# A change to a kernel

A Trainium2 kernel in raw Bass. Each change is traced through the code before it is run; then its result is given, and at the end why.

## The inputs

From the reference program:

~~~python
D_MODEL = 1024
BATCH = 1
SEQ = 256
DEPTH = 2
DEC_BATCH = 8
DEC_SEQ = 4
PAST_LEN = 1024
PAGE_SIZE = 128
N_A_LAYERS = DEPTH // 2
N_B_LAYERS = DEPTH - N_A_LAYERS
D_RNN = D_MODEL
LRU_HEADS = 8
LRU_BW = D_RNN // LRU_HEADS
CONV_W = 4
LRU_C = 8.0
N_HEADS = 16
QK_NOPE = 64
QK_ROPE = 32
V_HEAD = 64
KV_LORA = 256
Q_LORA = 512
ROPE_THETA = 10000.0
SOFTMAX_SCALE = (QK_NOPE + QK_ROPE) ** -0.5
Q_BLOCK = 128
PEER_HEADS = 8
PEER_KEYS = 128
PEER_EXPERTS = PEER_KEYS * PEER_KEYS
PEER_DK = 256
PEER_TOPK = 16
PEER_BLOCK = 256
RMS_EPS = 1e-6
NEG_INF = -1e30
kernel_name = 'yoco_rglru_mla_peer_step'
~~~

The reference program's inputs, by name, type and shape:

~~~text
x_prompt: float32 [1, 256, 1024]
x_sample: float32 [8, 4, 1024]
cache_ckv: float32 [80, 128, 256]
cache_krope: float32 [80, 128, 32]
page_table: int32 [8, 8]
state_h: float32 [8, 1, 1024]
state_conv: float32 [8, 1, 3, 1024]
ln_mix: float32 [2, 1024]
ln_ffn: float32 [2, 1024]
ln_final: float32 [1024]
lru_w_in: float32 [1, 1024, 2048]
lru_conv_w: float32 [1, 4, 1024]
lru_conv_b: float32 [1, 1024]
lru_gate_a_w: float32 [1, 8, 128, 128]
lru_gate_a_b: float32 [1, 1024]
lru_gate_x_w: float32 [1, 8, 128, 128]
lru_gate_x_b: float32 [1, 1024]
lru_lambda: float32 [1, 1024]
lru_w_out: float32 [1, 1024, 1024]
kv_norm: float32 [1024]
w_dkv: float32 [1024, 256]
ckv_norm: float32 [256]
w_kr: float32 [1024, 32]
w_uk: float32 [256, 16, 64]
w_uv: float32 [256, 16, 64]
mla_w_dq: float32 [1, 1024, 512]
mla_q_norm: float32 [1, 512]
mla_w_uq: float32 [1, 512, 1536]
mla_w_o: float32 [1, 1024, 1024]
peer_w_q: float32 [2, 1024, 2048]
peer_subkeys: float32 [2, 8, 2, 128, 128]
peer_u: float32 [2, 16384, 1024]
peer_v: float32 [2, 16384, 1024]
~~~

## The kernel

This version passes the check below. Parts that the changes do not touch are left out, as marked.

~~~python
from contextlib import ExitStack
import numpy as np
import concourse.bass as bass
from concourse import mybir
F32 = mybir.dt.float32
F32R = mybir.dt.float32r
U32 = mybir.dt.uint32
I32 = mybir.dt.int32
ALU = mybir.AluOpType
ACT = mybir.ActivationFunctionType
AX_X = mybir.AxisListType.X
P = 128
D = 1024
DC = D // P
SEQ, DB, DS = 256, 8, 4
NSAMP = DB * DS
TOK = SEQ + NSAMP
# ... lines 18 to 21 left out
HIST = CONV - 1
HEADS, NOPE, ROPE, VH = 16, 64, 32, 64
LAT, QLORA = 256, 512
LC, QC = LAT // P, QLORA // P
SCALE = float(NOPE + ROPE) ** -0.5
PH, KEYS, TOPK = 8, 128, 16
EPS = 1e-6
# ... lines 29 to 40 left out
TILE = 1024
HALF = TILE // 2
PHASES = [("w_x", 8), ("w_gate", 8), ("w_out", 8), ("wq0", 16), ("u0", 128), ("v0", 128),
          ("kv", 4), ("w_dq", 4), ("w_uq", 8), ("w_o", 8), ("wq1", 16), ("u1", 128), ("v1", 128)]
FIRST = {}
# ... lines 46 to 58 left out
CW = XBW - HIST
X_LOADS = 4
GATE_LAG = 2
SCW = SEQ + DB * (1 + DS)
G_MIX0, G_FFN0, G_MIX1, G_FFN1, G_FIN, G_KV, G_CKV, G_Q = 0, 8, 16, 24, 32, 40, 48, 50
NGAIN = 54
C_W, C_B, C_GA, C_GX, C_LAM = 0, 32, 40, 48, 56
NLRU = 64
class Steps:
    def __init__(self, eng, sem):
        self.eng, self.sem, self.n = eng, sem, 0
    def __call__(self, ins):
        self.n += 1
        ins.then_inc(self.sem, 1)
        self.eng.wait_ge(self.sem, self.n)
def build(nc, a, o):
    with ExitStack() as ctx:
        BASE = (nc.sbuf_base + 63) // 64 * 64
        HBW = P * SEQ
        NX = HBW
        R0 = NX + 4 * TILE
        RAW = R0 + 4608
        HL = RAW + SLOTS * TILE
        KON = HL + 4 * TILE
        def at(name, word, shape, dt=F32):
            return nc.alloc_sbuf_tensor_at(name, shape, dt, offset=BASE + 4 * word)
        def sem(name):
            return ctx.enter_context(nc.semaphore(name))
        raw = [at(f"raw{s}", RAW + s * TILE, [P, TILE]) for s in range(SLOTS)]
        hi = [at(f"hi{s}", HL + s * TILE, [P, HALF], F32R) for s in range(4)]
        lo = [at(f"lo{s}", HL + s * TILE + HALF, [P, HALF], F32R) for s in range(4)]
        X = at("X", KON, [P, DC, TOK])
# ... lines 91 to 94 left out
        SA = at("SA", KON + 3136, [P, SLOT_STEPS])
        sel = at("sel", KON + 3168, [P, NSAMP])
        ident = at("ident", KON + 3200, [P, P])
        iota = at("iota", KON + 3328, [P, P])
        gains = at("gains", KON + 3456, [P, NGAIN])
        assert BASE + 4 * (KON + 3512 + 32) <= nc.sbuf_usable_end
        SQ = at("SQ", HL, [P, DC, TOK])
# ... lines 102 to 107 stand in the diff
        RVF = at("RVF", NX + 2720, [P, TOK])
        XB = at("XB", 0, [P, DC, XBW])
        XC = at("XC", 2520, [P, DC, XBW])
        RG = at("RG", 5040, [P, DC, XBW])
        IG = at("IG", 7560, [P, DC, XBW])
        T1 = at("T1", 10080, [P, DC, XBW])
        T2 = at("T2", 12600, [P, DC, XBW])
        LA = at("LA", 15120, [P, DC, SCW])
        LB = at("LB", 17488, [P, DC, SCW])
# ... lines 117 to 126 left out
        CV = at("CV", 31656, [P, DC, (1 + DB) * HIST])
        HB = at("HB", 0, [P, P, SEQ])
        XR = at("XR", NX, [P, D])
        ACC = at("ACC", NX, [P, D])
        XREP = at("XREP", NX + D, [P, DC * P])
        rows = [at(f"rows{b}", w, [P, D]) for b, w in enumerate((NX + D, NX + 2 * D, R0 + 2 * D, R0 + 3 * D))]
# ... lines 133 to 140 left out
        S = at("S", 24288, [P, 36, KEYS])
# ... lines 142 to 154 left out
        JT = at("JT", KON + 2560, [P, SEQ])
        GT = at("GT", KON + 2816, [P, SEQ])
        EU = at("EU", NX + D, [P, SEQ], U32)
        IU = at("IU", NX + D + SEQ, [P, SEQ], U32)
        JU = at("JU", NX + D + 2 * SEQ, [P, SEQ], U32)
        ohi = [at(f"ohi{b}", NX + D + 512 * b, [P, 4, P]) for b in range(2)]
        ohj = [at(f"ohj{b}", NX + 2 * D + 512 * b, [P, 4, P]) for b in range(2)]
        WH = [at(f"WH{b}", NX + 3 * D + SEQ * b, [P, SEQ], F32R) for b in range(2)]
        WL = [at(f"WL{b}", NX + 3 * D + 2 * SEQ + SEQ * b, [P, SEQ], F32R) for b in range(2)]
        LOWX = [at(f"LOWX{b}", NX + 3 * D + SEQ * b, [P, SEQ]) for b in range(2)]
        YT = at("YT", R0, [P, 2, D])
        GROW = at("GROW", R0, [P, D])
        XTS = at("XTS", R0 + D, [NSAMP, D])
        XT = at("XT", KON, [P, 2, D])
# ... lines 169 to 172 left out
        XM = at("XM", M0, [P, DC, TOK])
        AO = at("AO", M0, [P, DC, TOK])
        CT = at("CT", M0 + 2304, [P, LC, TOK])
        KR = at("KR", M0 + 2880, [P, TOK])
        KT = at("KT", M0 + 3168, [P, TOK])
        CN = at("CN", M0 + 3168, [NSAMP, LAT])
        M1 = M0 + 3456
        CQ = at("CQ", M1, [P, QC, TOK])
        CQN = at("CQN", M1 + 1152, [P, QC, TOK])
        CR = at("CR", M1 + 1152, [P, LC, TOK])
        QLS = at("QLS", M1, [P, LC, DB, HEADS * DS])
        QR = at("QR", M0, [ROPE, 2, HEADS, NSAMP])
        M2 = M1 + 2304
        QN = at("QN", M2, [P, HEADS // 2, TOK])
        QRC = at("QRC", M2 + 2304, [P, HEADS // 2, TOK])
        OL = at("OL", M1 + 1024, [P, LC, HEADS, NSAMP])
        M3 = M2 + 4608
        wuk = at("wuk", M3, [P, HEADS // 2, LAT])
        wukn = at("wukn", M3 + 2048, [P, LC, HEADS * NOPE])
        wuv = at("wuv", M3 + 4096, [P, LC, HEADS * VH])
        PS = [at(f"PS{b}", M3 + 1056 * b, [P, PAST + NSAMP]) for b in range(2)]
        PTS = at("PTS", M3 + 2112, [P, NPAGES + 1, P])
# ... lines 195 to 201 stand in the diff
        sstat = at("sstat", KON + 3512, [P, 2, 4, 4])
        smask = at("smask", M4 + 4224, [P, DB // 2, NSAMP])
        pages = at("pages", M4 + 4160, [1, DB * NPAGES], I32)
        assert M4 + 4480 <= RAW
        PP = [at(f"PP{b}", HL + 512 * b, [P, 512]) for b in range(4)]
        PT = [at(f"PT{b}", HL + 2048 + 512 * b, [P, 512]) for b in range(4)]
        COS = at("COS", KON + 2304, [P, TOK])
        SIN = at("SIN", KON + 2592, [P, TOK])
        QROT = at("QROT", KON + 2880, [P, TOK])
        causal = at("causal", M4 + 4352, [P, P])
        ps = [ctx.enter_context(nc.psum_tensor(f"ps{b}", [P, 512], F32)) for b in range(8)]
# ... lines 213 to 218 left out
        raw_full = [sem(f"raw_full{s}") for s in range(SLOTS)]
        x_in = [sem(f"x_in{k}") for k in range(X_LOADS)]
        gains_in, const_in, lam_in, lru_in, sk_in, mla_in, out_dma = map(sem, (
            "gains_in", "const_in", "lam_in", "lru_in", "sk_in", "mla_in", "out_dma"))
        sum_ready, gate_done, gate_act = map(sem, ("sum_ready", "gate_done", "gate_act"))
        page_in = [sem(f"page_in{x}") for x in range(4)]
        table_in = sem("table_in")
        os_ready = sem("os_ready")
        proj_done, proj_evac = sem("proj_done"), sem("proj_evac")
        sq_ready, ones_ready, ss_done, ms_ready, sqrt_ready, xn_ready, x_ready = map(sem, (
            "sq_ready", "ones_ready", "ss_done", "ms_ready", "sqrt_ready", "xn_ready", "x_ready"))
        act_step, dve_step, pool_step = sem("act_step"), sem("dve_step"), sem("pool_step")
        sp_act, sp_dve = sem("sp_act"), sem("sp_dve")
        hist_ready, xc_ready, z_ready, at_ready, m2_ready, m_ready, y_ready, st_ready = map(sem, (
            "hist_ready", "xc_ready", "z_ready", "at_ready", "m2_ready", "m_ready", "y_ready", "st_ready"))
        s_done, s_evac, xh_ready, xl_ready = map(sem, ("s_done", "s_evac", "xh_ready", "xl_ready"))
        xg_ready, xgh_ready, xgl_ready = map(sem, ("xg_ready", "xgh_ready", "xgl_ready"))
        hi_ready, lo_ready, mm_done, h_evac = map(sem, ("hi_ready", "lo_ready", "mm_done", "h_evac"))
        topk_done, tr_done, ex_ready, gt_ready, gates_done = map(sem, (
            "topk_done", "tr_done", "ex_ready", "gt_ready", "gates_done"))
        xrep_ready, se_ready, row_used, act_done, sa_ready = map(sem, (
            "xrep_ready", "se_ready", "row_used", "act_done", "sa_ready"))
        row_in = [sem(f"row_in{b}") for b in range(ROW_BUFS)]
        yt_act, yt_dve, y_turned = sem("yt_act"), sem("yt_dve"), sem("y_turned")
        oh_ready, g_done, g_used, h_late, one_ready = map(sem, (
            "oh_ready", "g_done", "g_used", "h_late", "one_ready"))
        kr_ready, ct_ready, cnt_done, cn_ready, qr_ready, qr_in = map(sem, (
            "kr_ready", "ct_ready", "cnt_done", "cn_ready", "qr_ready", "qr_in"))
        sc_done, nm_ready, p_exp, p_ready, pt_done, pt_ready, pv_done, ol_ready = map(sem, (
            "sc_done", "nm_ready", "p_exp", "p_ready", "pt_done", "pt_ready", "pv_done", "ol_ready"))
        gate_ready = sem("gate_ready")
# ... lines 250 to 255 stand in the diff
        ys_done, zs_ready, zs_sum, zs_ms, zs_root, ys_fin = map(sem, (
            "ys_done", "zs_ready", "zs_sum", "zs_ms", "zs_root", "ys_fin"))
        z_added, z_sum, z_ms, z_root = map(sem, ("z_added", "z_sum", "z_ms", "z_root"))
        PLAIN, EVAC = {}, {}
        n = 0
        for name, k in [("w_x", 8), ("w_gate", 8), ("w_out", 8), ("kv", 4), ("w_dq", 4),
                        ("w_uq", 8), ("q_lat", 4), ("v_up", 1), ("w_o", 8)]:
            PLAIN[name] = n
            EVAC[name] = n - COUNT["kv"] if "kv" in PLAIN and name != "kv" else n
            n += k
        def last_use(phase, k):
            if phase in SPLIT:
                return lo_ready, SPLIT[phase] + 2 * k + 2
            return proj_done, PLAIN[phase] + k + 1
# ... lines 270 to 273 left out
        def _(sp):
            for k in range(X_LOADS):
                part = slice(k * DC // X_LOADS, (k + 1) * DC // X_LOADS)
                sp.dma_start(X[:, part, :], a["x"][:, part, :]).then_inc(x_in[k], 16)
            def load(t, s):
                src = a["stream"][t] if isinstance(t, int) else \
                    a["stream"][bass.ds(t, 1)].rearrange("a p f -> (a p) f")
                sp.dma_start(raw[s][:], src).then_inc(raw_full[s], 16)
            before = None
            for phase, count in PHASES:
                t0 = FIRST[phase]
                def load_pages(b):
# ... lines 286 to 290 left out
                    for j, number in enumerate(numbers):
                        page = a["pool"][bass.ds(number, 1)].rearrange("a p f -> (a p) f")
                        sp.dma_start(pg[x][:, j, :], page).then_inc(page_in[x], 16)
                if phase == "w_dq":
# ... lines 295 to 319 left out
                sp.wait_ge(y_fin, k + 1)
                cols = slice(half * 512, (half + 1) * 512)
                sp.dma_start(o["y"][:, nb, cols], XT[:, nb, cols]).then_inc(out_dma, 16)
            sp.wait_ge(out_dma, 16 * 9)
        @block.tensor
        def _(pe):
            def full(phase, i, s):
# ... lines 327 to 333 stand in the diff
                mm = pe.matmul(ps[7][:, 0:TOK], one[:], sq[:, c, :], start=c == 0, stop=last)
                if last:
                    mm.then_inc(ss_done, 1)
            def norm(k):
                for c in range(N_CHUNKS[k]):
                    norm_chunk(k, c)
            def add_and_norm(phase, xin, come, k):
                project(phase, xin, come=come, follow=lambda t: norm_chunk(k, t - 2) if t >= 2 else None)
                norm_chunk(k, DC - 2)
                norm_chunk(k, DC - 1)
            def project(phase, xin, chunks=DC, come=None, follow=None):
                def tile(i, s):
                    full(phase, i, s)
                    p = EVAC[phase] + s
                    if not isinstance(i, int) or i * SLOTS + p - 3 > 0:
                        pe.wait_ge(proj_evac, i * SLOTS + p - 3)
                    for c in range(chunks):
                        if come is not None and isinstance(i, int) and s == 0:
                            pe.wait_ge(come[0], come[1] + c + 1)
                        mm = pe.matmul(ps[s][:, 0:TOK], raw[s][:, c * P:(c + 1) * P], xin[:, c, :],
                                       start=c == 0, stop=c == chunks - 1)
                    mm.then_inc(proj_done, 1)
                    if follow:
                        follow(i * SLOTS + s)
                for s in range(SLOTS):
                    tile(0, s)
                if COUNT[phase] > SLOTS:
                    with pe.Fori(1, COUNT[phase] // SLOTS) as i:
                        for s in range(SLOTS):
                            tile(i, s)
            def experts(l):
# ... lines 365 to 468 left out
                def v_tile(i, s, first, last):
                    for half in range(2):
# ... lines 471 to 474 left out
                        for nb in range(2):
                            t = slice(nb * P, (nb + 1) * P)
                            for n, (w, x) in enumerate(((WH, hi), (WL, hi), (WH, lo))):
                                mm = pe.matmul(ps[4 + 2 * half + nb][:], w[s % 2][:, t], x[k % 4][:],
                                               start=first and n == 0, stop=last and n == 2, skip_group_check=True)
                        mm.then_inc(mm_done, 1)
                def turn_x(nb):
                    for half in range(2):
                        for c in range(4):
                            mm = pe.transpose(ps[2 * nb + half][:, c * P:(c + 1) * P],
                                              X[:, 4 * half + c, nb * P:(nb + 1) * P], ident[:])
# ... lines 486 to 488 left out
                if l == 1:
                    pe.wait_ge(h_late, LATE * 2)
                    for half in range(2):
                        for c in range(4):
                            mm = pe.transpose(ps[half][0:NSAMP, c * P:(c + 1) * P], X[:, 4 * half + c, SEQ:TOK], ident[:])
# ... lines 494 to 516 left out
                for k, c in enumerate(CHUNK_ORDER):
# ... lines 518 to 520 left out
                    if k == DC - 1:
                        pe.wait_ge(x_ready, DC * l + 1)
# ... lines 523 to 527 left out
            def mixer_tile(phase, t):
                full(phase, t // SLOTS, t % SLOTS)
                p = EVAC[phase] + t
                if p >= SLOTS:
                    pe.wait_ge(proj_evac, p - 3)
                for c in range(DC):
                    if phase == "w_x" and t == 0:
                        pe.wait_ge(xn_ready, XN_MIX0 + c + 1)
                    mm = pe.matmul(ps[t % SLOTS][:, 0:TOK], raw[t % SLOTS][:, c * P:(c + 1) * P], XN[:, c, :],
                                   start=c == 0, stop=c == DC - 1)
                mm.then_inc(proj_done, 1)
# ... lines 539 to 545 left out
            for t in range(2 * DC):
                mixer_tile(("w_x", "w_gate")[t // DC], t % DC)
                if t == 0:
                    pe.wait_ge(ones_ready, 1)
                    pe.wait_ge(sum_ready, 1)
                    pe.matmul(ps[7][:, 0:TOK], ones[:], SQ[:, 0, :], start=True, stop=True).then_inc(ss_done, 1)
                if t == GATE_LAG:
                    pe.wait_ge(lru_in, 16)
                if GATE_LAG <= t <= DC:
                    gate_pair(t - GATE_LAG)
                if t == DC:
                    gate_pair(DC - 1)
# ... lines 558 to 574 stand in the diff
            mm.then_inc(cnt_done, 1)
            norm(4)
            pe.wait_ge(mla_in, 16 * MLA_LOADS)
# ... lines 578 to 583 stand in the diff
                                   start=c == 0, stop=c == LC - 1)
                mm.then_inc(k_done, 1)
            pe.wait_ge(proj_evac, EVAC["w_dq"] + 4)
            for kb in range(2):
                for half in range(2):
                    for c in range(LC):
                        mm = pe.matmul(ps[2 * kb + half][:], CT[:, c, kb * P:(kb + 1) * P],
                                       wuv[:, c, half * 512:(half + 1) * 512], start=c == 0, stop=c == LC - 1)
                    mm.then_inc(vv_done, 1)
            pe.wait_ge(xn_ready, XN_Q + QC)
            pe.wait_ge(cn_ready, 1)
            pe.wait_ge(k_evac, HEADS // 2)
            for t in range(8):
                i, s = divmod(t, SLOTS)
                full("w_uq", i, s)
                pe.wait_ge(proj_evac, EVAC["w_uq"] + (t - 3 if t < 4 else 4))
                if t < 4:
                    pe.wait_ge(vv_evac, t + 1)
                for half in range(2):
                    for c in range(QC):
                        mm = pe.matmul(ps[s + 4 * half][:, 0:TOK], raw[s][:, (half * QC + c) * P:(half * QC + c + 1) * P],
                                       CQN[:, c, :], start=c == 0, stop=c == QC - 1)
                mm.then_inc(proj_done, 1)
            pe.wait_ge(proj_evac, EVAC["q_lat"])
            for c in range(LC):
                for h in range(HEADS):
# ... lines 610 to 612 left out
                    if h >= HEADS - 2:
                        mm.then_inc(proj_done, 1)
            pe.wait_ge(proj_evac, EVAC["q_lat"] + 4)
            def d_scores(d):
# ... lines 617 to 620 left out
                for i in range(ns):
# ... lines 622 to 625 left out
                    for par in range(2):
                        h, out = heads[par][i], ps[2 * (d % 2) + par][:, i * kk:(i + 1) * kk]
                        r = slice(NOPE * (h % 2), NOPE * (h % 2) + NOPE)
                        mm = pe.matmul(out, QRC[r, h // 2, q], KR[r, 0:kk], start=False, stop=True)
# ... lines 630 to 653 left out
            def s_scores(j):
# ... lines 655 to 661 left out
                def queries(b):
                    return [QLS[:, c, b, :] for c in range(LC)] + [QRP[:, b, :]]
                for half in range(2):
                    p4 = slice(4 * half, 4 * half + 4)
                    for k in range(3):
                        for par in range(2):
                            b = 2 * j + par
                            t = pg[b % 4]
                            keys = t[:, p4, LAT + k * PAGE:LAT + (k + 1) * PAGE] if k < LC else t[0:ROPE, p4, 2 * LAT:]
                            pe.matmul(ps[bk + half][64 * par:64 * par + 64, :], queries(b)[k], keys,
                                      start=k == 0, stop=k == 2)
                keys = [CT[:, c, SEQ:TOK] for c in range(LC)] + [KR[0:ROPE, SEQ:TOK]]
# ... lines 674 to 742 left out
            mm.then_inc(proj_done, 1)
            pe.wait_ge(ao_ready, DUOS)
            pe.wait_ge(proj_evac, EVAC["w_o"])
# ... lines 746 to 748 left out
        def _(act):
            link = Steps(act, act_step)
            def square(k, src, came, meanwhile=None, order=None):
                for c in range(N_CHUNKS[k]):
                    came(c)
                    act.activation(SQ[:, c, :], src[:, order[c] if order else c, :], ACT.Square)\
                        .then_inc(sq_ready, 1)
                if meanwhile:
                    meanwhile()
                act.wait_ge(ms_ready, k + 1)
                act.activation(RV[:], RV[:], ACT.Sqrt).then_inc(sqrt_ready, 1)
            def evacuate(phase, write):
                def tile(i, s):
                    act.wait_ge(proj_done, i * SLOTS + PLAIN[phase] + s + 1)
                    write(i * SLOTS + s, s).then_inc(proj_evac, 1)
                with act.Fori(0, COUNT[phase] // SLOTS) as i:
                    for s in range(SLOTS):
                        tile(i, s)
            def at_chunk(t, k):
                return t[:, bass.ds(k, 1), :].rearrange("p a n -> p (a n)")
            def experts(l):
# ... lines 770 to 780 left out
                for c in range(DC):
                    act.wait_ge(proj_evac, added + c + 1)
                    act.activation(SQF[:, c, :], X[:, c, :], ACT.Square).then_inc(sq_ready, 1)
                    act.wait_ge(xg_ready, DC * l + c + 1)
                    act.activation(XGH[:, c, :], XP[:, c, :], ACT.Copy).then_inc(xgh_ready, 1)
# ... lines 786 to 789 left out
                act.wait_ge(ms_ready, kn + 1)
                act.activation(RVF[:], RVF[:], ACT.Sqrt).then_inc(sqrt_ready, 1)
                split(0, 2, wq)
                split(0, 3, wq)
                for t in range(SLOTS, COUNT[wq]):
                    split(t // SLOTS, t % SLOTS, wq)
                    if t - SLOTS < DC:
                        c = t - SLOTS
                        act.wait_ge(xn_ready, (XN_FFN0, XN_FFN1)[l] + c + 1)
                        act.activation(XH[:, c, :], XP[:, c, :], ACT.Copy).then_inc(xh_ready, 1)
# ... lines 800 to 808 left out
                for unit in range(S_UNITS):
                    k = S_UNITS * l + unit
                    act.wait_ge(s_done, k + 1)
                    if unit < 2:
                        act.activation(XR[:, unit * 512:(unit + 1) * 512], ps[4 + k % 4][:], ACT.Copy).then_inc(s_evac, 1)
                    else:
                        dst = 32 if unit == 2 else 4 * (unit - 3)
                        act.activation(S[:, dst:dst + 4, :], ps[4 + k % 4][:].rearrange("p (q k) -> p q k", q=4),
                                       ACT.Copy).then_inc(s_evac, 1)
# ... lines 818 to 830 left out
                def low_x(i, s, first=False):
# ... lines 832 to 834 left out
                    act.activation(LOWX[s % 2][:], ps[s % SLOTS][:, SEQ:], ACT.Copy).then_inc(lowx_ready, 1)
# ... lines 836 to 873 left out
                else:
                    act.dma_start(GROW[:], a["gfin"]).then_inc(grow_in, 16)
                    for t in range(SLOTS, 4 * SLOTS):
                        v_tile(t // SLOTS, t % SLOTS)
                        if t in (5, 6):
                            act.wait_ge(xts_done, 1)
                            act.activation(XTS[:, (t - 5) * 512:(t - 4) * 512], ps[t - 5][0:NSAMP, :], ACT.Copy)\
                                .then_inc(xts_ready, 1)
                        if t >= 12:
                            nb, half = divmod(t - 12, 2)
                            act.wait_ge(xt_done, 2)
                            act.activation(XT[:, nb, half * 512:(half + 1) * 512], ps[2 * nb + half][:], ACT.Copy)\
# ... lines 886 to 909 left out
                for half in (1, 0):
                    act.activation(YT[:, 0, half * 512:(half + 1) * 512], ps[4 + 2 * half][:], ACT.Copy).then_inc(yt_act, 1)
            act.dma_start(gains[:], a["gains"]).then_inc(gains_in, 16)
# ... lines 913 to 923 left out
            square(0, X, lambda c: act.wait_ge(x_in[c * X_LOADS // DC], 16), decay)
            for k in range(2 * DC):
                c = k // 2
                dst, bias = ((RG, C_GA), (IG, C_GX))[k % 2]
                act.wait_ge(gate_done, k + 1)
                act.activation(dst[:, c, 0:CW], ps[4 + k % 3][:, 0:CW], ACT.Sigmoid,
# ... lines 930 to 939 left out
            for c in range(DC):
                act.wait_ge(proj_evac, EVAC["w_gate"] + c + 1)
# ... lines 942 to 944 left out
            act.dma_start(o["conv"], CV[:]).then_inc(out_dma, 16)
            act.wait_ge(out_dma, 32)
            experts(0)
            def load_mla():
                act.dma_start(pages[:], a["pages"]).then_inc(table_in, 16)
                for t, name in ((COS, "cos"), (SIN, "sin"), (QROT, "qrot"), (causal, "causal"), (wukn, "wukn"), (wuv, "wuv"),
# ... lines 951 to 968 stand in the diff
            for t in range(HEADS // 2):
                act.wait_ge(k_done, t + 1)
                act.activation(KN[:, t, :], ps[5 + t % 2][:, 0:SEQ], ACT.Copy).then_inc(k_evac, 1)
            act.wait_ge(qr_ready, 1)
            for q in range(4):
                par, part = divmod(q, 2)
                act.dma_start(QR[:].rearrange("r a (i h) n -> r a h i n", h=2)[:, part, par],
                              QRC[ROPE * q:ROPE * (q + 1), :, SEQ:TOK]).then_inc(qr_in, 16)
            for t in range(4):
                act.wait_ge(proj_done, PLAIN["w_uq"] + 4 + t + 1)
                act.activation(QN[:, 2 * t, :], ps[t][:, 0:TOK], ACT.Copy)
                act.activation(QN[:, 2 * t + 1, :], ps[4 + t][:, 0:TOK], ACT.Copy).then_inc(proj_evac, 1)
            for p in range(4):
                c, par = divmod(p, 2)
                act.wait_ge(proj_done, PLAIN["q_lat"] + p + 1)
                act.activation(QLS[:, c].rearrange("p b (i h t) -> p h i b t", h=2, t=DS)[:, par],
                               ps[p][:, 0:SEQ].rearrange("p (i b t) -> p i b t", b=DB, t=DS), ACT.Copy)\
                    .then_inc(proj_evac, 1)
            def d_exp(d):
# ... lines 988 to 992 left out
                for par in range(2):
                    x = 2 * (d % 2) + par
                    for i in range(ns):
                        ins = act.activation(PP[x][:, i * kk:(i + 1) * kk], ps[x][:, i * kk:(i + 1) * kk], ACT.Exp,
                                             bias=stat[:, d % 2, 1, 4 * par + i:4 * par + i + 1], scale=SCALE,
                                             accum_out=stat[:, d % 2, 2, 4 * par + i:4 * par + i + 1])
                    ins.then_inc(p_exp, 1)
            def d_turn(d):
                for par in range(2):
# ... lines 1002 to 1004 left out
                    act.activation(PT[2 * (d % 2) + par][:], ps[4 + par][:], ACT.Copy).then_inc(pt_ready, 1)
# ... lines 1006 to 1014 left out
            def s_turn(j):
# ... lines 1016 to 1018 left out
                for k in range(2):
                    to = 3 * (j % 2) if j else 6
                    act.activation(PTS[:, 4 * k:4 * k + 4, :], ps[to + k][:].rearrange("p (j q) -> p j q", q=P), ACT.Copy)
                act.activation(PTS[0:NSAMP, NPAGES, :], ps[3 * (j % 2) + 2][0:NSAMP, P:2 * P], ACT.Copy).then_inc(pt_ready, 1)
            def s_out(j):
# ... lines 1024 to 1026 left out
                act.activation(OS[:], ps[6][:, 0:LAT], ACT.Copy).then_inc(os_ready, 1)
            def s_back(j):
                act.wait_ge(ot_done, j + 1)
                for par in range(2):
                    n0 = DS * (2 * j + par)
                    ins = act.activation(OL[:, :, :, n0:n0 + DS], ps[7][:, 0:LC * P].rearrange(
                        "p (c b h t) -> p b c h t", c=LC, b=2, t=DS)[:, par], ACT.Copy)
                ins.then_inc(ol_ready, 1)
# ... lines 1035 to 1055 left out
            s_back(3)
            act.wait_ge(proj_done, PLAIN["v_up"] + 1)
            act.activation(AO[:, :, SEQ:TOK], ps[0][:, 0:SEQ].rearrange("p (k n) -> p k n", n=NSAMP), ACT.Copy)\
                .then_inc(proj_evac, 1)
            experts(1)
        @block.vector
        def _(dve):
# ... lines 1063 to 1070 stand in the diff
                link(dve.reciprocal(rt[:], rv[:]))
            def scaled(dst, src, gain, chunks, ready=None):
                for c in range(chunks):
                    ins = dve.scalar_tensor_tensor(dst[:, c, :], src[:, c, :], gains[:, gain + c:gain + c + 1], RT[:],
                                                   ALU.mult, ALU.mult)
                    if ready:
                        ins.then_inc(ready, 1)
                return ins
            def add_to_x(phase, l):
# ... lines 1080 to 1083 left out
                gain = (G_FFN0, G_FFN1)[l]
                for c in range(DC):
                    dve.wait_ge(proj_done, PLAIN[phase] + c + 1)
                    dve.tensor_tensor(X[:, c, :], X[:, c, :], ps[c % SLOTS][:, 0:TOK], ALU.add).then_inc(proj_evac, 1)
                    dve.wait_ge(proj_evac, EVAC[phase] + c + 1)
                    dve.tensor_scalar(XP[:, c, :], X[:, c, :], gains[:, gain + c:gain + c + 1], None, ALU.mult)\
# ... lines 1090 to 1093 left out
            def per_head(fn, count):
                for k in range(count):
                    ins = fn(k)
                link(ins)
            def topk(at, heads, slot, l):
# ... lines 1099 to 1114 left out
                link(dve.tensor_tensor(c4, v[:, :, 0, :].unsqueeze(3).broadcast_to(wide),
                                       v2.unsqueeze(2).broadcast_to(wide), ALU.add))
# ... lines 1117 to 1132 left out
                for t in range(2):
# ... lines 1134 to 1137 left out
                    link(dve.tensor_reduce(EE[:, t, 0:n], eq, AX_X, ALU.add))
                dve.tensor_tensor(E[:, slot:slot + n], EE[:, 0, 0:n], EE[:, 1, 0:n], ALU.add).then_inc(topk_done, 1)
            def experts(l):
                kn = (1, 5)[l]
                inv_rms(kn, D)
                dve.wait_ge(xgl_ready, DC * (l + 1))
                link(dve.tensor_copy(RTB, RTF[:]))
                def normed(c):
                    dve.tensor_tensor(XP[:, c, :], XP[:, c, :], RTB, ALU.mult).then_inc(xn_ready, 1)
                for c in range(NORMED_FIRST):
                    normed(c)
                for t in range(COUNT[f"wq{l}"]):
                    dve.wait_ge(mm_done, SPLIT[f"wq{l}"] + 2 * (t + 1))
                    dve.tensor_tensor(QT[:, t, :], ps[t % SLOTS][:, 0:TOK], RTF[:], ALU.mult).then_inc(h_evac, 1)
# ... lines 1152 to 1161 left out
                dve.tensor_scalar(SE[:], E[:, 2 * P:SLOTS_ALL], float(EXPERTS * l), None, ALU.add).then_inc(se_ready, 1)
# ... lines 1163 to 1193 left out
                def oh_j(i, s, t):
                    b = (i - FIRST_G // SLOTS) * SLOTS + s
                    ins = dve.tensor_scalar(ohj[s % 2][:, t, :], ips, JT[:, bass.ds(b * 4 + t, 1)],
                                            GT[:, bass.ds(b * 4 + t, 1)], ALU.is_equal, ALU.mult)
                    if t == 3:
                        ins.then_inc(oh_ready, 1)
# ... lines 1200 to 1216 left out
                def sum_parts(i, s):
                    dve.wait_ge(lowx_ready, i * SLOTS + s - FIRST_G + TWO_PART * l + 1)
                    t = ps[s % SLOTS][:, 0:SEQ]
                    dve.tensor_tensor(t, t, LOWX[s % 2][:], ALU.add).then_inc(h_summed, 1)
# ... lines 1221 to 1247 left out
                last = P // SLOTS - 1
                apply(last, -1)
                for s in range(-2, 2):
                    if s < 1:
                        sum_parts(last, s + 1)
                    late_mult(last, s)
                def v_rest(i, s):
                    for half in range(2):
# ... lines 1256 to 1260 left out
                        dve.tensor_tensor(lo[k % 4][:], raw[s][:, half * HALF:(half + 1) * HALF],
                                          hi[k % 4][:].bitcast(F32), ALU.subtract).then_inc(lo_ready, 1)
                def row(n):
                    b, k = n % ROW_BUFS, n % SLOT_STEPS
                    dve.wait_ge(row_in[b], 16 * ((2 * SLOT_STEPS * l + n) // ROW_BUFS + 1))
                    if n < SLOT_STEPS:
                        dve.tensor_tensor_reduce(rows[b][:], rows[b][:], XR[:], 1.0, 0.0, ALU.mult, ALU.add,
# ... lines 1268 to 1273 left out
                    else:
                        dve.wait_ge(row_used, 2 * SLOT_STEPS * l + n)
                        dve.scalar_tensor_tensor(ACC[:], rows[b][:], SA[:, k:k + 1], ACC[:], ALU.mult, ALU.add)\
                            .then_inc(row_used, 1)
                def last_tokens():
                    dve.wait_ge(zs_sum, 1)
                    dve.tensor_scalar(FS[0:NSAMP, 2, 1:2], FS[0:NSAMP, 2, 0:1], 1.0 / D, EPS, ALU.mult, ALU.add)\
# ... lines 1281 to 1286 left out
                    for k in range(4):
# ... lines 1288 to 1290 left out
                        dve.tensor_tensor(XT[:, nb, cols], XT[:, nb, cols], ps[4 + 2 * half + nb][:], ALU.add)\
                            .then_inc(z_added, 1)
                    dve.wait_ge(z_sum, 4)
                    link(dve.tensor_tensor(FS[:, 3, 0:2], FS[:, 0, 0:2], FS[:, 1, 0:2], ALU.add))
                    dve.tensor_scalar(FS[:, 3, 0:2], FS[:, 3, 0:2], 1.0 / D, EPS, ALU.mult, ALU.add).then_inc(z_ms, 1)
# ... lines 1296 to 1305 left out
                for t in range(P):
                    v_rest(t // SLOTS, t % SLOTS)
                    if t < 2:
                        late_mult(last, t + 2)
# ... lines 1310 to 1312 left out
                    if l == 1 and t == P - 3:
                        dve.wait_ge(ys_done, 1)
                        for half in range(2):
                            cols = slice(half * 512, (half + 1) * 512)
                            ins = dve.tensor_tensor(XTS[:, cols], XTS[:, cols], ps[half][0:NSAMP, :], ALU.add)
                        ins.then_inc(zs_ready, 1)
                    if l == 1 and t == P - 1:
                        last_tokens()
                        return
# ... lines 1322 to 1332 stand in the diff
                dve.wait_ge(x_in[c * X_LOADS // DC], 16)
                dve.tensor_scalar(XN[:, c, :], X[:, c, :], gains[:, G_MIX0 + c:G_MIX0 + c + 1], None, ALU.mult)\
                    .then_inc(xn_ready, 1)
            dve.wait_ge(sp_act, 1)
            dve.tensor_scalar(SP[:, 2, :], SP[:, 1, :], 1.0, None, ALU.add).then_inc(sp_dve, 1)
            inv_rms(0, D)
            dve.wait_ge(sp_dve, 1)
            dve.wait_ge(lam_in, 16 * 3)
            def evacuate_x(c):
                dve.wait_ge(proj_done, PLAIN["w_x"] + c + 1)
                dve.tensor_tensor(XB[:, c, HIST:HIST + SEQ], ps[c % SLOTS][:, 0:SEQ], RT[:, 0:SEQ], ALU.mult)
                dve.tensor_tensor(XB[:, c, HIST + SEQ:XBW].rearrange("p (b t) -> p b t", b=DB)[:, :, HIST:],
                                  ps[c % SLOTS][:, SEQ:TOK].rearrange("p (b t) -> p b t", b=DB),
                                  RT[:, SEQ:TOK].rearrange("p (b t) -> p b t", b=DB), ALU.mult).then_inc(proj_evac, 1)
                dve.wait_ge(proj_evac, EVAC["w_x"] + c + 1)
            def conv(c):
                for k in range(CONV):
                    w, src = lru[:, C_W + k * DC + c:C_W + k * DC + c + 1], XB[:, c, k:k + CW]
                    if k == 0:
                        ins = dve.tensor_scalar(XC[:, c, 0:CW], src, w, lru[:, C_B + c:C_B + c + 1], ALU.mult, ALU.add)
                    else:
                        ins = dve.scalar_tensor_tensor(XC[:, c, 0:CW], src, w, XC[:, c, 0:CW], ALU.mult, ALU.add)
                    if k < CONV - 1:
                        link(ins)
                ins.then_inc(xc_ready, 1)
# ... lines 1358 to 1362 left out
            def evacuate_gate(c):
                dve.wait_ge(proj_done, PLAIN["w_gate"] + c + 1)
                dve.tensor_tensor(GATE[:, c, :], ps[c % SLOTS][:, 0:TOK], RT[:], ALU.mult).then_inc(proj_evac, 1)
# ... lines 1366 to 1368 left out
            link(dve.tensor_scalar(SP[:, 4, :], SP[:, 2, :], -1.0, None, ALU.add))
# ... lines 1370 to 1375 left out
            link(dve.tensor_tensor(SP[:, 6, :], SP[:, 6, :], SP[:, 7, :], ALU.add))
            link(dve.tensor_scalar(SP[:, 8, :], lru[:, C_LAM:C_LAM + DC], -1.0, 0.0, ALU.mult, ALU.max))
            link(dve.tensor_tensor(SP[:, 8, :], SP[:, 8, :], SP[:, 6, :], ALU.add))
# ... lines 1379 to 1384 left out
            for c in range(DC - GATE_LAG - 1, DC):
                if c == DC - 1:
                    evacuate_gate(0)
                ins = gate_inputs(c)
            link(ins)
            evacuate_gate(1)
            dve.wait_ge(at_ready, 1)
            dve.scalar_tensor_tensor(T1[:, :, 0:CW], T2[:, :, 0:CW], 1.0, T1[:, :, 0:CW], ALU.add, ALU.mult)\
# ... lines 1393 to 1403 left out
            for c in range(DC):
                link(dve.tensor_tensor_scan(LH[:, c, :], LA[:, c, :], LB[:, c, :], 0.0, ALU.mult, ALU.add))
# ... lines 1406 to 1412 left out
            dve.tensor_copy(CV[:, :, 0:HIST], XB[:, :, SEQ:SEQ + HIST])
            for c in range(DC):
                dve.tensor_copy(HS[:, c, 1:].unsqueeze(2), sample_cols(LH, DS)[:, c])
                ins = dve.tensor_copy(CV[:, c, HIST:].rearrange("p (b t) -> p b t", b=DB),
                                      XB[:, c, HIST + SEQ:XBW].rearrange("p (b t) -> p b t", b=DB)[:, :, DS:])
            ins.then_inc(st_ready, 1)
# ... lines 1419 to 1441 stand in the diff
                dve.wait_ge(vv_done, k + 1)
                dve.tensor_copy(VV[:, kb, half * 512:(half + 1) * 512], ps[k][:]).then_inc(vv_evac, 1)
            for t in range(4):
                s = t
                dve.wait_ge(proj_done, PLAIN["w_uq"] + t + 1)
                p = 2 * t
                dve.tensor_tensor(QRC[:, p, :], ps[s][:, 0:TOK], QROT[:], ALU.mult)
                ins = dve.tensor_tensor(QRC[:, p + 1, :], ps[4 + s][:, 0:TOK], QROT[:], ALU.mult)
                ins.then_inc(proj_evac, 1)
            dve.wait_ge(proj_evac, EVAC["w_uq"] + 4)
            dve.memset(stat[:, 0, 3, 7:8], 0.0).then_inc(qr_ready, 1)
            def d_max(d):
# ... lines 1454 to 1457 left out
                for par in range(2):
                    sc = ps[2 * (d % 2) + par][:].rearrange("p (i k) -> p i k", k=kk)[:, :, kk - P:kk]
                    ins = dve.tensor_tensor(sc, sc, causal[:].unsqueeze(1).broadcast_to([P, ns, P]), ALU.add)
                link(ins)
                for par in range(2):
                    sc = ps[2 * (d % 2) + par][:].rearrange("p (i k) -> p i k", k=kk)
                    ins = dve.tensor_reduce(st[:, 0, 4 * par:4 * par + ns], sc, AX_X, ALU.max)
                link(ins)
# ... lines 1466 to 1484 left out
            def s_max(j):
# ... lines 1486 to 1491 left out
                link(dve.tensor_tensor(p[:, PAST:], ps[bk + 2][:, 0:NSAMP], smask[:, j, :], ALU.add))
# ... lines 1493 to 1497 left out
            def s_norm(j):
# ... lines 1499 to 1501 left out
                link(dve.tensor_reduce(st[:, 3, 0:1], st[:, 2, 0:3], AX_X, ALU.add))
# ... lines 1503 to 1523 left out
            dve.wait_ge(proj_done, PLAIN["v_up"] + 1)
            ones_for(5)
# ... lines 1526 to 1528 left out
        def _(pool):
            link = Steps(pool, pool_step)
            pool.wait_ge(sq_ready, 1)
            for c in range(1, DC):
                pool.wait_ge(sq_ready, c + 1)
                ins = pool.tensor_tensor(SQ[:, 0, :], SQ[:, 0, :], SQ[:, c, :], ALU.add)
                if c < DC - 1:
                    link(ins)
            ins.then_inc(sum_ready, 1)
            pool.wait_ge(lam_in, 16 * 3)
            pool.memset(XB[:, :, 0:HIST], 0.0)
            for c in range(DC):
# ... lines 1541 to 1543 left out
                ins = pool.tensor_copy(LB[:, c, SEQ:SCW].rearrange("p (b t) -> p b t", b=DB)[:, :, 0:1],
                                       h0[:, c, :].unsqueeze(2))
            ins.then_inc(hist_ready, 1)
            for l in range(2):
                if l == 1:
                    pool.wait_ge(qr_in, 16 * 4)
                    pool.tensor_tensor(QRP[:].rearrange("p b (h t) -> p h b t", t=DS),
                                       QR[:, 0].rearrange("p h (b t) -> p h b t", t=DS),
                                       QR[:, 1].rearrange("p h (b t) -> p h b t", t=DS), ALU.add).then_inc(qs_ready, 1)
                def low_part(i, k):
                    half = slice((k % 2) * HALF, (k % 2 + 1) * HALF)
                    pool.wait_ge(hi_ready, i * (2 * SLOTS) + SPLIT[f"wq{l}"] + k + 1)
                    pool.tensor_tensor(lo[k % 4][:], raw[k // 2][:, half], hi[k % 4][:].bitcast(F32), ALU.subtract)\
# ... lines 1557 to 1569 left out
                pool.wait_ge(xn_ready, (XN_FFN0, XN_FFN1)[l] + DC)
# ... lines 1571 to 1589 left out
NORMED_FIRST = 2
AT_EXP = 12
AT_TURN = 13
ROW_TILE = 3
SA_TILE = 60
S_UNITS = 11
CHUNK_ORDER = (4, 5, 6, 7, 0, 1, 2, 3)
# ... lines 1597 to 1602 stand in the diff
    f = np.float32
    half = ROPE // 2
    inv = np.power(f(10000.0), -np.arange(half, dtype=f) / f(half)).astype(f)
    pos = np.concatenate([np.arange(SEQ), np.tile(PAST + np.arange(DS), DB)]).astype(f)
    ang = inv[:, None] * pos[None, :]
    cos = np.tile(np.cos(ang), (P // half, 1)).astype(f)
# ... lines 1609 to 1618 left out
def kernel(**inputs):
# ... lines 1620 to 1637 left out
    for l in range(2):
# ... lines 1639 to 1642 left out
        put(f"v{l}", x["peer_v"][l].reshape(P, P, D).transpose(1, 0, 2))
    swap = np.concatenate([np.arange(ROPE // 2, ROPE), np.arange(ROPE // 2)])
    put("kv", tiles(x["w_dkv"]))
    for s, w in ((2, x["w_kr"]), (3, x["w_kr"][:, swap])):
        stream[FIRST["kv"] + s] = np.tile(w.reshape(DC, P, ROPE), (1, 1, P // ROPE)).transpose(1, 0, 2).reshape(P, -1)
    put("w_dq", tiles(x["mla_w_dq"][0]))
# ... lines 1649 to 1654 left out
    xs = x["x_sample"].reshape(NSAMP, D)
    arrays = {
        "stream": stream,
        "u_rows": x["peer_u"].reshape(2 * EXPERTS, D),
        "v_rows": x["peer_v"].reshape(2 * EXPERTS, D),
        "x": features(np.concatenate([x["x_prompt"][0], xs])),
        "gains": np.concatenate([cols(x["ln_mix"][0]), cols(x["ln_ffn"][0]), cols(x["ln_mix"][1]),
# ... lines 1662 to 1671 left out
        "wukn": x["w_uk"].reshape(LC, P, HEADS * NOPE).transpose(1, 0, 2),
        "wuv": x["w_uv"].reshape(LC, P, HEADS * VH).transpose(1, 0, 2),
        "pool": np.concatenate([
            x["cache_ckv"], x["cache_ckv"].reshape(NPOOL, PAGE, LC, P).transpose(0, 3, 2, 1).reshape(NPOOL, P, LC * PAGE),
# ... lines 1676 to 1680 left out
    outs = {"y": (P, 2, D), "ys": (NSAMP, D), "h": (P, DC, 1 + DB), "conv": (P, DC, (1 + DB) * HIST),
            "ckv": (P, LC, TOK), "kr": (ROPE, TOK)}
# ... lines 1683 to 1690 left out
    y, ys = r["out_y"].transpose(1, 0, 2).reshape(SEQ, D), r["out_ys"]
# ... lines 1692 to 1698 left out
~~~

## The check

Each version is built for the chip and then run in the instruction-level simulator with its race detector on. The run must end, and the outputs must be finite and agree with the reference within bounds. A version can fail by a data race, a semaphore race, a deadlock, NaN or inf, wrong values, a read of memory that it has not written, or a refusal by the build. The simulator fills memory that was never written with NaN and refuses most reads of bytes that still belong to an earlier tile.

## Change 1, to the kernel above

~~~diff
--- before.py
+++ after.py
@@ -102,6 +102,7 @@
         ones = at("ones", HL + 2304, [P, P])
         RT = at("RT", HL + 2432, [P, TOK])
         RV = at("RV", HL + 2720, [P, TOK])
+        RTK = at("RTK", HL + 3008, [P, TOK])
         SQF = at("SQF", NX, [P, DC, TOK])
         onesF = at("onesF", NX + 2304, [P, P])
         RTF = at("RTF", NX + 2432, [P, TOK])
@@ -195,7 +196,7 @@
         OS = at("OS", M3 + 3264, [P, LAT])
         QRP = at("QRP", M3 + 3520, [ROPE, DB, HEADS * DS])
         M4 = M3 + 6144
-        XNK = at("XNK", M4, [P, DC, TOK])
+        XNK = at("XNK", M2, [P, DC, TOK])
         KN = at("KN", M4, [P, HEADS // 2, SEQ])
         VV = at("VV", M4 + 2048, [P, 2, HEADS * VH])
         stat = at("stat", M4 + 4096, [P, 2, 4, 8])
@@ -250,6 +251,7 @@
         lowx_ready, h_summed = sem("lowx_ready"), sem("h_summed")
         k_done, k_evac, vv_done, vv_evac, ao_ready, ot_done = map(sem, (
             "k_done", "k_evac", "vv_done", "vv_evac", "ao_ready", "ot_done"))
+        cr_ready = sem("cr_ready")
         y_fin, qs_ready, kv_free = sem("y_fin"), sem("qs_ready"), sem("kv_free")
         xts_done, xts_ready, xt_done, xt_ready, grow_in = map(sem, (
             "xts_done", "xts_ready", "xt_done", "xt_ready", "grow_in"))
@@ -327,7 +329,7 @@
                 pe.wait_ge(raw_full[s], i * 16 + 16 * (FIRST[phase] // SLOTS + 1))
             def norm_chunk(k, c):
                 if c == 0:
-                    pe.wait_ge(ones_ready, k + 1)
+                    pe.wait_ge(ones_ready, ONES_AT[k])
                 pe.wait_ge(sq_ready, N_BEFORE[k] + c + 1)
                 last = c == N_CHUNKS[k] - 1
                 one, sq = (onesF, SQF) if k in FFN_NORMS else (ones, SQ)
@@ -558,17 +560,28 @@
             pe.wait_ge(const_in, 16 * 3)
             add_and_norm("w_out", Y, (y_ready, 0), 1)
             experts(0)
-            norm(2)
             for s in range(4):
                 full("kv", 0, s)
+            for k, c in enumerate(CHUNK_ORDER):
+                pe.wait_ge(xn_ready, XN_KV + k + 1)
+                for s in range(4):
+                    mm = pe.matmul(ps[s][:, 0:TOK], raw[s][:, c * P:(c + 1) * P], XNK[:, c, :],
+                                   start=k == 0, stop=k == DC - 1)
+                    if k == DC - 1:
+                        mm.then_inc(proj_done, 1)
+            norm(2)
+            for t in range(4):
+                full("w_dq", 0, t)
+                if t == 3:
+                    norm(3)
+                    pe.wait_ge(kv_free, 1)
                 for c in range(DC):
-                    pe.wait_ge(xn_ready, XN_KV + c + 1)
-                    mm = pe.matmul(ps[s][:, 0:TOK], raw[s][:, c * P:(c + 1) * P], XNK[:, c, :],
+                    if t == 0:
+                        pe.wait_ge(xn_ready, XN_MIX1 + c + 1)
+                    mm = pe.matmul(ps[DQ_BANK[t]][:, 0:TOK], raw[t][:, c * P:(c + 1) * P], XM[:, c, :],
                                    start=c == 0, stop=c == DC - 1)
                 mm.then_inc(proj_done, 1)
-            norm(3)
-            pe.wait_ge(kv_free, 1)
-            project("w_dq", XM, come=(xn_ready, XN_MIX1))
+            pe.wait_ge(proj_evac, EVAC["w_dq"] + 1)
             pe.wait_ge(ct_ready, 1)
             for c in range(LC):
                 mm = pe.transpose(ps[4][0:NSAMP, c * P:(c + 1) * P], CT[:, c, SEQ:TOK], ident[:])
@@ -578,6 +591,8 @@
             for t in range(HEADS // 2):
                 if t >= 2:
                     pe.wait_ge(k_evac, t - 1)
+                else:
+                    pe.wait_ge(proj_evac, EVAC["w_dq"] + 2 + t)
                 out = ps[5 + t % 2]
                 for c in range(LC):
                     mm = pe.matmul(out[:, 0:SEQ], wukn[:, c, t * P:(t + 1) * P], CT[:, c, 0:SEQ],
@@ -951,18 +966,11 @@
                                 (wuk, "wuk"), (smask, "smask")):
                     act.dma_start(t[:], a[name]).then_inc(mla_in, 16)
             square(2, X, lambda c: act.wait_ge(x_ready, c + 1), load_mla, order=CHUNK_ORDER)
-            for s in range(LC):
-                act.wait_ge(proj_done, PLAIN["kv"] + s + 1)
-                ins = act.activation(CR[:, s, :], ps[s][:, 0:TOK], ACT.Copy)
-                if s == LC - 1:
-                    link(ins)
-            act.wait_ge(xn_ready, XN_MIX1 + DC)
-            square(3, CR, lambda c: None)
-            evacuate("w_dq", lambda k, s: act.activation(at_chunk(CQ, k), ps[s][:, 0:TOK], ACT.Copy))
+            square(3, CR, lambda c: act.wait_ge(cr_ready, c + 1))
+            square(4, CQ, lambda c: act.wait_ge(proj_evac, EVAC["w_dq"] + c + 1))
             act.wait_ge(cnt_done, 1)
             act.wait_ge(kr_ready, 1)
             act.activation(CN[:], ps[4][0:NSAMP, 0:LAT], ACT.Copy).then_inc(cn_ready, 1)
-            square(4, CQ, lambda c: act.wait_ge(proj_evac, EVAC["w_dq"] + 4))
             act.wait_ge(ct_ready, 1)
             act.dma_start(o["ckv"], CT[:]).then_inc(out_dma, 16)
             act.dma_start(o["kr"], KR[0:ROPE, :]).then_inc(out_dma, 16)
@@ -1063,8 +1071,8 @@
             link = Steps(dve, dve_step)
             def ones_for(k):
                 dve.memset((onesF if k in FFN_NORMS else ones)[:], 1.0).then_inc(ones_ready, 1)
-            def inv_rms(k, width):
-                rt, rv = (RTF, RVF) if k in FFN_NORMS else (RT, RV)
+            def inv_rms(k, width, out=None):
+                rt, rv = (RTF, RVF) if k in FFN_NORMS else (out or RT, RV)
                 dve.wait_ge(ss_done, k + 1)
                 dve.tensor_scalar(rv[:], ps[7][:, 0:TOK], 1.0 / width, EPS, ALU.mult, ALU.add).then_inc(ms_ready, 1)
                 dve.wait_ge(sqrt_ready, k + 1)
@@ -1322,11 +1330,17 @@
                 dve.wait_ge(mm_done, SPLIT[f"v{l}"] + 2 * COUNT[f"v{l}"])
                 for half in (1, 0):
                     dve.tensor_copy(YT[:, 1, half * 512:(half + 1) * 512], ps[5 + 2 * half][:]).then_inc(yt_dve, 1)
-                ones_for((2, 6)[l])
+                ones_for(2)
+                def gained(dst, c, gain, ready):
+                    dve.wait_ge(x_ready, ready)
+                    dve.tensor_scalar(dst[:, c, :], X[:, c, :], gains[:, gain + c:gain + c + 1], None, ALU.mult)\
+                        .then_inc(xn_ready, 1)
                 for k, c in enumerate(CHUNK_ORDER):
                     dve.wait_ge(y_turned, DC * l + k + 1)
                     dve.tensor_tensor(X[:, c, :], X[:, c, :], ps[CHUNK_BANK[k]][:, 0:TOK], ALU.add).then_inc(x_ready, 1)
-                dve.wait_ge(x_ready, DC * (l + 1))
+                    if k:
+                        gained(XNK, CHUNK_ORDER[k - 1], G_KV, k)
+                gained(XNK, CHUNK_ORDER[DC - 1], G_KV, DC)
             ones_for(0)
             dve.wait_ge(gains_in, 16)
             for c in range(DC):
@@ -1419,23 +1433,31 @@
             ones_for(1)
             add_to_x("w_out", 0)
             experts(0)
-            inv_rms(2, D)
-            scaled(XNK, X, G_KV, DC, xn_ready)
-            scaled(XM, X, G_MIX1, DC, xn_ready)
+            for c in range(DC):
+                dve.tensor_scalar(XM[:, c, :], X[:, c, :], gains[:, G_MIX1 + c:G_MIX1 + c + 1], None, ALU.mult)\
+                    .then_inc(xn_ready, 1)
+            inv_rms(2, D, RTK)
+            dve.wait_ge(proj_done, PLAIN["kv"] + 4)
+            for s in range(LC):
+                dve.tensor_tensor(CR[:, s, :], ps[s][:, 0:TOK], RTK[:], ALU.mult).then_inc(cr_ready, 1)
             dve.wait_ge(mla_in, 16 * MLA_LOADS)
-            dve.wait_ge(proj_done, PLAIN["kv"] + 4)
             dve.tensor_tensor(KR[:], ps[2][:, 0:TOK], COS[:], ALU.mult)
             link(dve.tensor_tensor(KT[:], ps[3][:, 0:TOK], SIN[:], ALU.mult))
-            dve.tensor_tensor(KR[:], KR[:], KT[:], ALU.add).then_inc(kr_ready, 1)
-            dve.wait_ge(act_step, 2)
-            dve.wait_ge(xn_ready, XN_MIX1 + DC)
+            dve.wait_ge(cr_ready, LC)
+            link(dve.tensor_tensor(KR[:], KR[:], KT[:], ALU.add))
+            dve.tensor_tensor(KR[:], KR[:], RTK[:], ALU.mult).then_inc(kr_ready, 1)
             dve.wait_ge(kr_ready, 1)
             dve.memset(stat[:, 0, 3, 7:8], 0.0).then_inc(kv_free, 1)
-            ones_for(3)
+            def latent_queries(t):
+                dve.wait_ge(proj_done, PLAIN["w_dq"] + t + 1)
+                dve.tensor_tensor(CQ[:, t, :], ps[DQ_BANK[t]][:, 0:TOK], RTK[:], ALU.mult).then_inc(proj_evac, 1)
+            for t in range(3):
+                latent_queries(t)
             inv_rms(3, LAT)
             scaled(CT, CR, G_CKV, LC).then_inc(ct_ready, 1)
-            ones_for(4)
+            latent_queries(3)
             inv_rms(4, QLORA)
+            dve.wait_ge(proj_evac, EVAC["w_dq"] + 4)
             scaled(CQN, CQ, G_Q, QC, xn_ready)
             for k in range(4):
                 kb, half = divmod(k, 2)
@@ -1597,6 +1619,8 @@
 CHUNK_BANK = (0, 1, 2, 3, 4, 5, 6, 0)
 FFN_NORMS = (1, 5)
 N_CHUNKS = [8, 8, 8, LC, QC, 8, 8]
+ONES_AT = (1, 2, 3, 3, 3, 4)
+DQ_BANK = (4, 5, 6, 0)
 N_BEFORE = [sum(N_CHUNKS[:k]) for k in range(7)]
 XN_MIX0, XN_FFN0, XN_KV, XN_MIX1, XN_Q, XN_FFN1 = 0, 8, 16, 24, 32, 36
 def shape_constants():
~~~

### Trace

1. Hunks in order.
 - `RTK` at HL+3008, 288 words.
 - `XNK` moves from M4 to M2, 2304 words.
 - New semaphore `cr_ready`.
 - `norm_chunk` waits `ONES_AT[k]`.
 - PE: kv matmuls (banks 0-3) come before `norm(2)`, chunk by chunk in `CHUNK_ORDER`; w_dq goes to banks 4, 5, 6, 0; waits on `proj_evac` for banks 4, 5, 6.
 - ACT: the CR copies and the w_dq evacuation go; squares 3 and 4 follow `cr_ready` and `proj_evac`.
 - DVE: `inv_rms` gets an `out`; `gained` writes XNK inside the turn loop of experts; XM, CR, KR and CQ are made on DVE, the last three with RTK; `ones_for(3)` and `ones_for(4)` go.
 - Constants `ONES_AT`, `DQ_BANK`.

2. RTK space. HL holds 4096 words. SQ takes 0-2303, ones 2304-2431, RT 2432-2719, RV 2720-3007, RTK 3008-3295. `lo[2]` (HL+2560..3071) and `hi[3]` (HL+3072..3583) overlap it, but those belong to split phases; v0 is finished at `dve.wait_ge(mm_done, ...)`, before RTK is written. PT[1] and PT[2] also overlap it, in attention, after the last CQ read. Closed.

3. XNK space. M4 = M0+16512 and `M4 + 4480 <= RAW` with RAW = 41472 gives M0 <= 20480, so M2 = M0+5760 <= 26240 and XNK ends by 28544, inside HB (0-32767). HB's contents are consumed once the v0 matmuls have completed, and DVE waits for exactly those. QN at M2 is written after w_uq, long after the kv matmuls. wuk starts at M2+4608. No overlap.

4. Ones count. Increments: `ones_for(0)` 1, `(1)` 2, `(2)` 3, `(5)` 4. `ONES_AT` = (1,2,3,3,3,4) matches norms 0 to 5. Index 6 would fail, yet no printed call uses norm 6; the final norm goes through `z_sum`. The tile at HL+2304 is untouched through norms 3 and 4.

5. xn_ready counts. After experts(0)'s norm 16 increments exist. XNK gives 17 to 24 in `CHUNK_ORDER`, XM 25 to 32 in natural order. PE waits `XN_KV + k + 1` with c from `CHUNK_ORDER`, and `XN_MIX1 + c + 1` for XM. Both agree with the write orders. `gained(..., k)` waits `x_ready` k for the chunk of trip k-1, which closes the DVE read-after-write on X; the last call waits 8, covering XM too.

6. PSUM at the kv start. Which engine still uses banks 0-3 when PE begins? DVE's loop reads `ps[CHUNK_BANK[k]]` with `CHUNK_BANK` = (0,1,2,3,4,5,6,0): trips 0, 1, 2, 3 and 7 read banks 0, 1, 2, 3 and 0. The DVE order is:
 - k=0: wait y_turned 1, read bank 0.
 - k=1: read bank 1, then `gained` for trip 0's chunk, xn_ready = 17.
 - k=2: read bank 2, then xn_ready = 18.
 - k=3: read bank 3, xn_ready = 19.
 - k=7: read bank 0, xn_ready = 23; the last `gained` gives 24.

7. PE's side. In the turn loop PE's only printed wait on DVE's adds is, for k=7, `pe.wait_ge(x_ready, DC * l + 1)`, which is x_ready >= 1 so that bank 0 may be reused. Then come four `full("kv", 0, s)`, which wait for weight DMAs, and `pe.wait_ge(xn_ready, XN_KV + k + 1)`, value 17 at k=0. At 17 DVE has read banks 0 and 1 only. PE then issues start=True matmuls into ps[0], ps[1], ps[2] and ps[3]. Bank 2 still owes DVE trip 2, bank 3 trip 3, and bank 0 trip 7, whose transposed chunk was just placed there.

8. Is there another ordering? The old code ran `norm(2)` first: it waited `sq_ready` N_BEFORE[2]+8, and ACT's last square waits x_ready 8, so all DVE bank reads were done before kv wrote. That is the wait that left with the move. The raw_full wait hangs on SP loads gated by use of the slots, not by DVE's adds. A wait of k=1 (18) comes too late, since the k=0 matmuls already target all four banks. Lines 523 to 527 are left out; they sit at the turn loop's tail, where the transposes and y_turned increments belong, and no printed line there waits for x_ready 8.

9. Consequence. A PE write and a DVE read of one bank and quadrant are unordered. The Trainium skill's PSUM page says the hardware does not arbitrate such a pair: it raises a collision, and readers mostly get wrong data. For bank 0 the matmul with start=True also overwrites the transposed chunk before trip 7 adds it to X, so values would be damaged as well if kv weights are already resident.

10. Later banks. w_dq t=0 to 2 write banks 4, 5, 6 after `norm(2)`, hence after all turns were read. t=3 writes bank 0 after `kv_free`, after CR and KR have read banks 0-3. The transpose into bank 4 waits proj_evac +1; banks 5 and 6 wait +2 and +3. In order.

11. Deadlock? `norm(3)` needs cr_ready, from DVE after `inv_rms(2)`, which needs `norm(2)`, already issued. DVE's `latent_queries(0..2)` need tiles that PE finishes before `norm(3)`. `latent_queries(3)` comes after `ct_ready`, while PE needs `norm(3)` and kv_free for t=3, not `ct_ready`. No cycle.

12. Scaling. kv and w_dq inputs carry gain only; CR, KR and CQ are multiplied by RTK, which is the same normalisation by linearity. KR: product and sum are linked, then scaled. SQ reuse is covered by ms_ready before each next square. RV reuse is covered by the linked reciprocal. Every new tensor_tensor has at most one PSUM input.

13. act_step. One `link` fewer on ACT; the printed consumer `dve.wait_ge(act_step, 2)` is removed with it. Other consumers are unprinted.

14. Weighing. The only fault found is the unordered kv write into banks 2, 3 and 0 against DVE's turn reads. It follows from printed waits on every schedule, so the race detector is expected to report it first, before any value comparison.

Verdict before the run: it fails with a data race (chance of passing: 7 in 100).

### Result

The version failed with a data race.

~~~text
PsumBankConflict: PSUM bank conflict (core 0): PE WRITE(ps2) and the earlier DVE READ(ps2) both use PSUM bank 2, partitions 0-31, and nothing orders them: the earlier instruction is DVE instruction #1536 and engine PE is only synchronized with DVE instructions through #1535.
Prior Instruction I-9147 : DVE TensorTensor wait:S[y_turned]>=3 out=[dt.float32@X_61_set+1728:[[2304, 128], [1, 288]]] in=[dt.float32@X_61_set+1728:[[2304, 128], [1, 288]], dt.float32@ps2_set:[[512, 128], [1, 288]]] op=AluOpType.add  update:S[x_ready]++1
Current Instruction I-3205 :  PE Matmult out=[dt.float32@ps2_set:[[512, 128], [1, 288]]] in=[dt.float32@XNK_170_set+1152:[[2304, 128], [1, 288]], dt.float32@raw2_51_set+512:[[1024, 128], [1, 128]]] start_tensor_calc=True stop_tensor_calc=False tile_size=(128, 128) tile_position=(0, 0) 
~~~

## Trying a fix

Step 7 found this: PE's write of ps2 is ordered through DVE #1535, not #1536, the add waiting for `y_turned` 3. A repair must order kv's first write after all eight adds; `x_ready` 8 covers bank 0's second turn too.

~~~diff
--- before.py
+++ after.py
@@ -563,4 +563,5 @@
             for s in range(4):
                 full("kv", 0, s)
+            pe.wait_ge(x_ready, DC)
             for k, c in enumerate(CHUNK_ORDER):
                 pe.wait_ge(xn_ready, XN_KV + k + 1)
~~~

Each add on DVE increments `x_ready`, so the count 8 orders every turn read of banks 0 to 3 before the first kv matmul. The adds need only `y_turned`, whose transposes PE has already issued, so no cycle arises. The per-chunk waits still guard XNK, and `norm(2)` stays behind kv. The remaining risk is a fault in the moved w_dq work or in left-out lines that the bank conflict hid; the printed counts and overlaps look consistent. Chance of passing: 85 in 100.

The patched version passed the check.

The run confirms that PE's wait on `x_ready` 8 removes the conflict and that no other fault showed; it is not proven on a chip, where the patched version was not run. The patch cures the fault. It gives up the overlap of kv matmuls with the turn adds: tiles s = 1, 2 and 3 need `x_ready` 2, 3 and 4, and s = 0 needs 8 while it stays in bank 0. The first kv write must follow all eight adds only because it goes to bank 0. That the transposes were already issued rests on left-out lines.

## Why change 1 failed

Formerly `norm(2)` stood before the kv matmuls. It waited for all the squares, and so for every turn add, before PE could write those banks. That wait was not the only cover: the old XNK was written after `inv_rms(2, D)`, so its first `xn_ready` count also came after every add. Now `gained` writes XNK inside the turn loop, and its first count vouches for that chunk and the adds before it, not for the banks that the later adds still read.

The deciding rule is in the Trainium skill's PSUM page: two engines on one bank and quadrant at once collide, without arbitration, and reads mostly return wrong data. On a chip the result can therefore be wrong when the accesses overlap, and bank 0 could be overwritten before its add (not run).

The trace in hindsight. Steps 6 to 8 decided it, and they hold.

Step 8 left open whether unprinted lines 523 to 527 hold a covering `x_ready` wait; the message settles that nothing orders trip 2. The bank 0 and bank 3 parts in steps 7 and 9 are not named by the message and were not run alone. The patched version closes both with the one wait for `x_ready` 8. Step 13 left other `act_step` consumers unseen; the patched version ran to its end, so none of them deadlocked in that run.

To carry over. When matmuls are moved ahead of a block whose waits covered earlier PSUM accesses, or their operand is produced earlier than before, list for each bank they write the last reads and writes by other engines. Check that some wait before the first write to that bank, directly or through another engine, orders it after those accesses, not merely after the operand's producer.
